# A change to a kernel

A Trainium2 kernel in Tile. Each change is traced through the code before it is run; then its result is given, and at the end why.

## The inputs

From the reference program:

~~~python
D_MODEL = 1024
BATCH = 1
SEQ = 2048
DEPTH = 1
ATTN_HEADS = 8
ATTN_KV_HEADS = 2
ATTN_HEAD_DIM = 64
WINDOW = 128
DN_HEADS = 4
DN_KEY_DIM = 128
DN_VALUE_DIM = 128
CONV_WIDTH = 4
CHUNK = 64
D_FF = 4 * D_MODEL
LN_EPS = 1e-5
RMS_EPS = 1e-6
DEEPNORM_ALPHA = (2 * DEPTH) ** 0.25
DEEPNORM_BETA = (8 * DEPTH) ** -0.25
ATTN_Q_W = ATTN_HEADS * ATTN_HEAD_DIM
ATTN_KV_W = ATTN_KV_HEADS * ATTN_HEAD_DIM
DN_QK_W = DN_HEADS * DN_KEY_DIM
DN_V_W = DN_HEADS * DN_VALUE_DIM
DN_CONV_W = 2 * DN_QK_W + DN_V_W
GATE_W = 2 * D_MODEL
SPLIT_POINTS = (
    ATTN_Q_W,
    ATTN_Q_W + ATTN_KV_W,
    ATTN_Q_W + 2 * ATTN_KV_W,
    ATTN_Q_W + 2 * ATTN_KV_W + DN_CONV_W,
    ATTN_Q_W + 2 * ATTN_KV_W + DN_CONV_W + DN_V_W,
    ATTN_Q_W + 2 * ATTN_KV_W + DN_CONV_W + DN_V_W + DN_HEADS,
    ATTN_Q_W + 2 * ATTN_KV_W + DN_CONV_W + DN_V_W + 2 * DN_HEADS,
)
IN_WIDTH = ATTN_Q_W + 2 * ATTN_KV_W + DN_CONV_W + DN_V_W + 2 * DN_HEADS + GATE_W
_drawn_inputs = setup_inputs
def setup_inputs(seed: int = 0) -> dict:
    key = jax.random.key(seed)
    ks = jax.random.split(key, 16)
    f32 = jnp.float32
    x = jax.random.normal(ks[0], (BATCH, SEQ, D_MODEL), f32)
    w_in = jax.random.normal(ks[1], (DEPTH, D_MODEL, IN_WIDTH), f32) * D_MODEL ** -0.5
    conv_w = jax.random.normal(ks[2], (DEPTH, CONV_WIDTH, DN_CONV_W), f32) * CONV_WIDTH ** -0.5
    attn_sinks = jax.random.normal(ks[3], (DEPTH, ATTN_HEADS), f32) * 0.5
    dn_a_log = jnp.log(jax.random.uniform(ks[4], (DEPTH, DN_HEADS), f32, 1.0, 16.0))
    dt = jnp.exp(jax.random.uniform(ks[5], (DEPTH, DN_HEADS), f32, float(np.log(1e-3)), float(np.log(1e-1))))
    dn_dt_bias = dt + jnp.log(-jnp.expm1(-dt))
    dn_norm_w = 1.0 + 0.02 * jax.random.normal(ks[6], (DEPTH, DN_VALUE_DIM), f32)
    w_attn_out = jax.random.normal(ks[7], (DEPTH, ATTN_Q_W, D_MODEL), f32) * ATTN_Q_W ** -0.5
    w_dn_out = jax.random.normal(ks[8], (DEPTH, DN_V_W, D_MODEL), f32) * DN_V_W ** -0.5
    w_out = jax.random.normal(ks[9], (DEPTH, D_MODEL, D_MODEL), f32) * (D_MODEL ** -0.5 * DEEPNORM_BETA)
    ln1_g = 1.0 + 0.02 * jax.random.normal(ks[10], (DEPTH, D_MODEL), f32)
    ln1_b = 0.02 * jax.random.normal(ks[11], (DEPTH, D_MODEL), f32)
    w_up = jax.random.normal(ks[12], (DEPTH, D_MODEL, D_FF), f32) * D_MODEL ** -0.5
    w_down = jax.random.normal(ks[13], (DEPTH, D_FF, D_MODEL), f32) * (D_FF ** -0.5 * DEEPNORM_BETA)
    ln2_g = 1.0 + 0.02 * jax.random.normal(ks[14], (DEPTH, D_MODEL), f32)
    ln2_b = 0.02 * jax.random.normal(ks[15], (DEPTH, D_MODEL), f32)
    return {"x": x, "w_in": w_in, "conv_w": conv_w, "attn_sinks": attn_sinks,
            "dn_a_log": dn_a_log, "dn_dt_bias": dn_dt_bias, "dn_norm_w": dn_norm_w,
            "w_attn_out": w_attn_out, "w_dn_out": w_dn_out, "w_out": w_out,
            "ln1_g": ln1_g, "ln1_b": ln1_b, "w_up": w_up, "w_down": w_down,
            "ln2_g": ln2_g, "ln2_b": ln2_b}
def setup_inputs(seed=0):
    import zlib
    import numpy as np
    out = dict(_drawn_inputs(seed))
    spreads = {}
    factors = {'attn_sinks': 200.0,
     'dn_a_log': 3.529,
     'dn_norm_w': 26.677,
     'ln1_g': 2.793,
     'ln1_b': 2.695,
     'ln2_g': 23.622,
     'ln2_b': 23.582,
     'w_attn_out': 5.894}
    for name, (base, spread) in spreads.items():
        noise = np.random.default_rng([zlib.crc32(name.encode()), seed]).standard_normal(out[name].shape)
        drawn = base * np.exp(spread * noise) if base else spread * noise
        out[name] = __import__('jax').numpy.asarray(drawn.astype(out[name].dtype))
    for name, factor in factors.items():
        out[name] = (out[name] * factor).astype(out[name].dtype)
    return out
~~~

## The kernel

This version passes the check below. Parts that the changes do not touch are left out, as marked.

~~~python
from contextlib import ExitStack, nullcontext
import concourse.bass as bass
import concourse.tile as tile
from concourse import mybir
from concourse._compat import with_exitstack
from concourse.masks import make_identity
F32 = mybir.dt.float32
F32R = mybir.dt.float32r
AF = mybir.ActivationFunctionType
ALU = mybir.AluOpType
PSUM = bass.MemoryType.PSUM
DRAM = bass.MemoryType.DRAM
P = 128
T = 2048
D = 1024
NK = D // P
TQ = 512
NQ = T // TQ
DFF = 4096
ALPHA = 2.0 ** 0.25
LN_EPS = 1e-5
EPS = 1e-6
NEG = -1e30
COL_AQ, COL_AK, COL_AV = 0, 512, 640
COL_DN, COL_DZ, COL_DB = 768, 2304, 2816
COL_GA, COL_GB = 2824, 3848
def bc(ap, n):
    return ap.unsqueeze(2).to_broadcast([ap.shape[0], ap.shape[1], n])
def bc_mid(ap, n):
    return ap.unsqueeze(1).to_broadcast([ap.shape[0], n, ap.shape[1]])
def flat(ap):
    return ap.rearrange("p a b -> p (a b)")
@with_exitstack
def hybrid_layer(ctx: ExitStack, tc: tile.TileContext, x, w_in, conv_w, sinks, a_log, dt_bias, norm_w,
                 w_attn, w_dn, w_out, ln1_g, ln1_b, w_up, w_down, ln2_g, ln2_b, out):
    nc = tc.nc
    V, A, G, PE = nc.vector, nc.scalar, nc.gpsimd, nc.tensor
    x = x[0]
    out = out[0]
    w_in, w_attn, w_dn, w_out, w_up, w_down = (w[0] for w in (w_in, w_attn, w_dn, w_out, w_up, w_down))
    uid = [0]
    def new(pool, shape, tag, bufs, dt=F32):
        uid[0] += 1
        name = f"{tag}_{uid[0]}"
        n = 1
        for s_ in shape[1:]:
            n *= s_
        if n < 64 and pool in tiny:
            pool = tiny[pool]
        if pool in offchip or n % 32 == 0:
            return pool.tile(shape, dt, tag=tag, name=name, bufs=bufs)
        t = pool.tile([shape[0], -(-n // 32) * 32], dt, tag=tag, name=name, bufs=bufs)[:, 0:n]
        if len(shape) == 2:
            return t
        names = "abc"[0:len(shape) - 1]
        return t.rearrange(f"p ({' '.join(names)}) -> p {' '.join(names)}", **dict(zip(names, shape[1:])))
    offchip = []
    tiny = {}
    dram = ctx.enter_context(tc.tile_pool(name="dram", bufs=1, space=DRAM))
# ... lines 60 to 62 left out
    tg_d = [new(dram, [P, 2 * NK, TQ], f"tg{q}", 1) for q in range(NQ)]
    x1_d = [new(dram, [P, D], f"x1{t}", 1) for t in range(T // P)]
    def pool(stack, name, **kw):
        p_ = stack.enter_context(tc.tile_pool(name=name, bufs=1, reuse_waits="tile", **kw))
        if kw:
            offchip.append(p_)
        return p_
# ... lines 70 to 74 left out
    WB = 2
    NG = 5
    H_EVAC, H_CONV, H_GRAM, H_BI = 6, 36, 12, 300
    H_INV, H_R, H_VN, H_ST = 11, 8, 8, 8
    H_S, H_T, H_O, H_A0, H_X = 24, 20, 10, 100, 3
    HP = 600
    BI = V
    ST = nc.gpsimd
    BO = nc.sync
    LO = V
# ... lines 85 to 87 left out
    def split(raw, hi, lo, lo_eng=None):
        A.activation(hi, raw, AF.Copy)
        (lo_eng or V).tensor_tensor(lo, raw, hi, ALU.subtract)
    wpools = [wpool]
    turn = [0]
    def raw_tile(shape):
        return new(wpools[turn[0] % len(wpools)], [P] + shape, "w", 3 * WB)
    def weights(src, shape, lo_eng=None, load=None):
        raw = raw_tile(shape)
        wp = wpools[turn[0] % len(wpools)]
        turn[0] += 1
        hi = new(wp, [P] + shape, "w", 3 * WB, F32R)
        lo = new(wp, [P] + shape, "w", 3 * WB, F32R)
        with tc.high_priority(offset=HP):
            if load is None:
                nc.sync.dma_start(raw, src)
            else:
                load(raw)
            split(raw, hi, lo, lo_eng)
        return hi, lo
    def acc_bank(shape=(P, TQ)):
        return new(pj, list(shape), "pj", 2)
    def rows(t0):
        return x[t0:t0 + P, :]
    def product(pp, wh, wl, xh, xl, nk, k0=0):
        n = 0
        for k in range(nk):
            for a, b in ((wh, xh), (wh, xl), (wl, xh)):
                PE.matmul(pp, lhsT=a[:, k0 + k, :], rhs=b[k // 4][:, k % 4, :], start=n == 0, stop=n == 3 * nk - 1)
                n += 1
    with ExitStack() as st:
# ... lines 119 to 127 left out
        def start(gen, wait=0):
            streams.append([gen, wait])
        def tick():
            for s_ in list(streams):
# ... lines 132 to 142 left out
        def drive(*fills):
            for fill in fills:
                for n in fill:
                    for _ in range(n):
                        tick()
        def drain():
            n = 0
            while streams:
                tick()
                n += 1
                assert n < 100000
# ... lines 154 to 173 left out
        def only(*gens):
            for gen in gens:
                for n in gen:
                    yield n
# ... lines 178 to 180 left out
        def load_db():
            nc.sync.dma_start(wdb_raw, w_in[:, COL_DB:COL_DB + 8].rearrange("(k p) c -> p k c", p=P))
            split(wdb_raw, wdb[:, :, 0:8], wdb[:, :, 8:16])
        def decay_half(dbp, xt_, kh):
            for k in range(4 * kh, 4 * kh + 4):
                for n in range(2):
                    PE.matmul(dbp, lhsT=wdb[:, k, :], rhs=xt_[n][kh][:, k % 4, :], start=k == 0 and n == 0, stop=k == 7 and n == 1)
                    yield 1
# ... lines 189 to 239 left out
        junk = new(sb, [P, P], "junk", 1)
        for q in range(NQ):
            xh, xl = xn
            done = {}
            def count(key):
                done[key] = done.get(key, 0) + 1
            def reached(key, n):
                return lambda: done.get(key, 0) >= n
# ... lines 248 to 268 left out
            def small(tag, bufs=1):
                return new(sb, [P, 4, 4], tag, bufs)
            def bank(shape=(P, 4, P)):
                return new(ps, list(shape), "d", 4)
            def t2(dt=F32):
                return new(sb, [P, 4, P], "t2", 6, dt)
# ... lines 275 to 278 left out
            def decay_proj():
                yield from decay_half(dbp0, (xh, xl), 1)
                start(decay(dbp0), 6)
                yield 1
# ... lines 283 to 342 left out
            def token_major(src):
                tp = bank()
                for c in range(4):
                    PE.transpose(tp[:, c, :], src[:, c, :], ident)
                return tp
            def key(h, which):
                dst = kq[:, h, :, which * P:which * P + P]
                def later():
                    tp = token_major(dst)
                    ssum = (ssk, ssq)[which]
                    for c in range(4):
                        A.activation(junk, tp[:, c, :], AF.Square, accum_out=ssum[:, c, h:h + 1])
                    if which == 0:
                        V.tensor_tensor(kd[:, :, h, :], tp, bc(kdec[:, :, h], P), ALU.mult)
                    count("qk")
                    return
                    yield
                def evac(pp):
                    conv((4, 0)[which] + h, dst, pp)
                    start(later(), H_CONV)
                return proj(COL_DN + ((4, 0)[which] + h) * P, evac, LO if which and h < 2 else G)
            def value(h):
                def later(vf):
                    tp = token_major(vf)
                    V.tensor_tensor(vs[:, :, h, :], tp, bc(vsc[:, :, h], P), ALU.mult)
                    count("v")
                    return
                    yield
                def evac(pp):
                    vf = new(sb, [P, 4, P], "vf", 1)
                    conv(8 + h, vf, pp)
                    start(later(vf), H_CONV)
                return proj(COL_DN + (8 + h) * P, evac, LO)
# ... lines 376 to 384 left out
                def halves(c, hp):
                    src = kq[:, 2 * hp:2 * hp + 2, c, :]
                    hi, lo = (t2(F32R).rearrange("p (h w) t -> p h (w t)", h=2) for _ in range(2))
                    split(src, hi, lo, V)
                    return hi, lo
# ... lines 390 to 458 left out
            def four(lhsT, rhs):
                r = bank()
                for h in range(4):
                    PE.matmul(r[:, h, :], lhsT=lhsT(h), rhs=rhs(h), start=True, stop=True)
                return r
# ... lines 464 to 505 left out
            def scan():
                nonlocal state
                yield reached("v", 4)
                for c in range(4):
# ... lines 510 to 531 left out
                    state = new(sb, [P, 4, P], "state", 2)
                    if s_old is not None:
                        for h in range(4):
                            V.scalar_tensor_tensor(state[:, h, :], s_old[:, h, :], egl[:, c, h:h + 1], sp[:, h, :], ALU.mult, ALU.add)
                    else:
                        V.tensor_copy(state, sp)
                    op = four(lambda h: at[:, c, h, :], lambda h: vn[:, h, :])
                    if s_old is not None:
                        V.tensor_tensor(o, op, o, ALU.add)
                    else:
                        V.tensor_copy(o, op)
                    sso = new(sb, [P, 4], "sso", 2)
                    for h in range(4):
                        A.activation(junk, o[:, h, :], AF.Square, accum_out=sso[:, h:h + 1])
                    V.scalar_tensor_tensor(sso, sso, 1.0 / P, eqc[:, c, :], ALU.mult, ALU.add)
                    ro = new(sb, [P, 4], "ro", 2)
# ... lines 548 to 553 left out
            def gate(h):
                def later(dz):
                    otp = bank()
                    for c in range(4):
                        PE.transpose(otp[:, c, :], vs[:, c, h, :], ident)
                    V.scalar_tensor_tensor(dz, flat(otp), nw[:, 0:1], dz, ALU.mult, ALU.mult)
                    ST.dma_start(yb_d[q][:, h, :], dz)
                    return
                    yield
                def evac(pp):
                    th = new(late, [P, TQ], "th", 1)
                    A.activation(th, pp, AF.Tanh, scale=0.5)
                    dz = new(late, [P, TQ], "dz", 2)
                    V.scalar_tensor_tensor(dz, th, 1.0, pp, ALU.add, ALU.mult)
                    start(later(dz), reached("on", 1))
                return proj(COL_DZ + h * P, evac)
            def merge_gate(m):
                def evac(pp):
                    tg = new(late, [P, TQ], "tg", 2)
                    A.activation(tg, pp, AF.Tanh, scale=0.5)
                    ST.dma_start(tg_d[q][:, m, :], tg)
                return proj(COL_GA + m * P, evac)
            def keys_evac(pp):
# ... lines 577 to 580 left out
                for j in range(2):
                    src = pp[64 * j:64 * j + 64, :]
                    own = slice(64 * j, 64 * j + 64)
                    oth = slice(64 - 64 * j, 128 - 64 * j)
                    A.activation(kh_all[own, j, P:], src, AF.Copy)
                    A.activation(kh_all[oth, j, P:], src, AF.Copy)
# ... lines 587 to 589 left out
                def later(vf):
                    vtp = new(ps, [P, 4, P], "at", 2)
                    for c in range(4):
                        PE.transpose(vtp[:, c, :], vf[:, c, :], ident)
                    for j in range(2):
                        src = vtp[:, :, 64 * j:64 * j + 64]
                        hi = v_all[:, 1:5, j, 64 * j:64 * j + 64]
                        A.activation(hi, src, AF.Copy)
                        V.tensor_tensor(v_all[:, 1:5, j, 64 - 64 * j:128 - 64 * j], src, hi, ALU.subtract)
                    count("av")
                    return
                    yield
# ... lines 602 to 605 left out
            def query(i):
                def evac(pp):
                    qs_ = new(sb, [P, 2, TQ], "qs", 4, F32R)
                    for hh in range(2):
                        own = slice(64 * hh, 64 * hh + 64)
                        oth = slice(64 - 64 * hh, 128 - 64 * hh)
                        A.activation(qs_[own, hh, :], pp[own, :], AF.Copy, scale=-0.125)
                        V.scalar_tensor_tensor(qs_[oth, hh, :], pp[own, :], -0.125, qs_[own, hh, :], ALU.mult, ALU.subtract)
                    qtiles[i] = qs_
                return proj(COL_AQ + i * P, evac)
            def attend(par):
                yield reached("av", 1)
                yield reached("gram", 1)
                yield (H_A0 if q < NQ - 1 else 20) + par * (H_S + H_T + H_O) // 2
                for i in range(4):
                    j = i // 2
                    yield lambda: i in qtiles
                    yield H_EVAC
                    qs_ = qtiles[i]
                    jr = slice(64 * j, 64 * j + 64)
                    jo = slice(64 - 64 * j, 128 - 64 * j)
                    for n in range(par, 4, 2):
                        qsl = slice(n * P, (n + 1) * P)
                        ksl = slice(n * P, n * P + 256)
                        sp = new(ps, [P, 2, 256], "at", 2)
                        for hh in range(2):
                            PE.matmul(sp[:, hh, :], lhsT=qs_[:, hh, qsl], rhs=kh_all[:, j, ksl], start=True, stop=False)
                            PE.matmul(sp[:, hh, :], lhsT=qs_[:, hh, qsl], rhs=kl_all[:, j, ksl], start=False, stop=True)
                        pr = new(sb, [P, 2, P + 1], "pr", 2)
                        G.tensor_copy(pr[:, :, P], nsink[:, 2 * i:2 * i + 2])
                        mx = new(sb, [P, 6], "mx", 2)
                        first = q == 0 and n == 0
                        A.activation(pr[:, :, 0:P], sp[:, :, P:], AF.Copy)
                        if first:
                            none = new(sb, [P, 2, P], "ot", 2)
                            G.memset(none, -NEG)
                        V.copy_predicated(pr[:, :, 0:P], later_key, none if first else sp[:, :, 0:P])
                        V.tensor_reduce(mx[:, 0:2], pr, mybir.AxisListType.X, ALU.min)
                        for hh in range(2):
# ... lines 645 to 655 left out
                        parts = [(own, n + 1)]
                        if not first:
                            prev = new(sb, [P, 2, 2, P], "ptl", 2, F32R)
                            G.affine_select(r4(prev), r4(own), [[0, 4], [-1, P]], ALU.is_gt, 0.0, 0, 1)
# ... lines 660 to 664 left out
                        for t, kb in parts:
                            for s_ in range(2):
                                PE.matmul(flat(op), lhsT=v_all[:, kb, j, :], rhs=flat(t[:, s_]), start=m == 0, stop=m == 2 * len(parts) - 1)
                                m += 1
                        ot = new(sb, [P, 2, P], "ot", 2)
# ... lines 670 to 674 left out
            def matrices():
                yield reached("decay", 1)
                yield from decay_matrices()
            def delta():
                yield reached("qk", 8)
                yield reached("dec", 4)
                yield 4
                yield from gram()
            first = key(0, 1)
            if q == 0:
                start(transpose_x(0, 1, xn), 3)
                for _ in range(12):
                    next(first)
                    tick()
                drain()
# ... lines 690 to 696 left out
            fills += [query(0), query(1)] + [value(h) for h in range(4)]
            mg = [merge_gate(m) for m in range(2 * NK)]
            fills += mg[0:NG] + [query(2), query(3)] + mg[NG:]
            fills += [gate(h) for h in range(4)]
            if q + 1 < NQ:
                xn = ([], [])
                drive(*fills[:-2])
                for f in fills[-2:]:
                    n = 0
                    while n < 12:
                        for _ in range(next(f)):
                            tick()
                        n += 1
# ... lines 710 to 712 left out
                drive(decay_half(dbp0, xn, 0))
            else:
                drive(*fills)
            drain()
# ... lines 717 to 720 left out
    lnpool = pool(ctx, "lnpool")
    lnt = pool(ctx, "lnt")
    offchip.append(lnt)
    wpools[:] = [wpool, wpool2]
    x1t_d = [new(dram, [P, 2, 2, 4, TQ], f"x1t{s}", 1) for s in range(2)]
    xsum_d = [new(dram, [P, 4, 4 * TQ], f"xsum{s}", 1) for s in range(2)]
    def slot(dt=F32R):
        t = new(wpools[turn[0] % 2], [P, 2, TQ], "w", 3 * WB, dt)
        turn[0] += 1
        return t
    def xslot(i, shape=(2, 4, TQ), dt=F32R):
        p_ = (xpool2, xpool2, xpool, xpool, xpool3, xpool3, xpool3)[i]
        return new(p_, [P] + list(shape), f"x{i}", 1, dt)
    rall = new(rpool, [P, 4, D], "r", 1)
    rn = [0]
    def row_tile():
        rn[0] += 1
        return rall[:, (rn[0] - 1) % 4, :]
    def layer_norm(*args, **kw):
        for _ in norm_steps(*args, **kw):
            pass
    def norm_steps(r, gt, bt_, mh, dst, stats=None, halves=False):
        if stats is None:
            stats = new(lnt, [P, 2, 6], "bn", 2)
            for i in range(2):
                V.bn_stats(stats[:, i, :], r[:, i * 512:(i + 1) * 512])
        mv = new(lnt, [P, 2], "mv", 2)
        V.bn_aggr(mv, stats.rearrange("p a b -> p (a b)"))
        rs = new(lnt, [P, 1], "rs", 2)
        V.tensor_scalar(rs, mv[:, 1:2], LN_EPS, None, ALU.add)
        G.tensor_tensor(rs, rs, mh, ALU.pow)
        yield
        parts = [slice(0, 512), slice(512, 1024)] if halves else [slice(0, D)]
        for c in parts:
            V.scalar_tensor_tensor(r[:, c], r[:, c], mv[:, 0:1], gt[:, c], ALU.subtract, ALU.mult)
        for c in parts:
            V.scalar_tensor_tensor(r[:, c], r[:, c], rs, bt_[:, c], ALU.mult, ALU.add)
            (nc.sync if halves else ST).dma_start(dst[:, c], r[:, c])
    def block_sums(t):
        G.tensor_tensor(t[:, 0], t[:, 1], t[:, 0], ALU.subtract)
        G.tensor_tensor(t[:, 1], t[:, 3], t[:, 1], ALU.subtract)
        yield
        G.tensor_tensor(t[:, 3], t[:, 3], t[:, 0], ALU.subtract)
        G.tensor_tensor(t[:, 2], t[:, 2], t[:, 3], ALU.subtract)
    def x_sums(s, tile_, n):
        for c in range(4 * TQ // n):
            cs = slice(c * n, c * n + n)
            t = tile_(c)
            G.dma_start(t, x1t_d[s].rearrange("p a b k t -> p (a b) (k t)")[:, :, cs])
            yield
            yield from block_sums(t)
            ST.dma_start(xsum_d[s][:, :, cs], t)
            yield
    SEVEN = (("A11", "B11", "X"), ("S1", "T1", "Z"), ("S2", "T2", "X"), ("A12", "B21", "Y"),
             ("S3", "T3", "X"), ("S4", "B22", "Z"), ("A22", "T4", "X"))
    LEFT = [a for a, _, _ in SEVEN]
    RIGHT = [b for _, b, _ in SEVEN]
    HOME = {"B11": 0, "T1": 1, "T2": 2, "T3": 3, "B21": 4, "B22": 5, "T4": 6}
    SUMS = {"T1": 0, "T3": 1, "T4": 2, "T2": 3}
    def x_source(s, name):
        if name in SUMS:
            return xsum_d[s][:, SUMS[name], :]
        return x1t_d[s][:, int(name[1]) - 1, int(name[2]) - 1].rearrange("p k t -> p (k t)")
    def x_half(s, i, hf, dst, raw):
        name = RIGHT[i]
        cs = slice(hf * D, hf * D + D)
        nc.sync.dma_start(raw, x_source(s, name)[:, cs])
        yield
        if hf == 0:
# ... lines 790 to 796 left out
    def x_operand(s, name, dst, raws, q, rest=0):
# ... lines 798 to 800 left out
        dst[name] = (hi, lo)
        parts = [(raw, slice(i * D, i * D + D)) for i, raw in enumerate(raws)]
        for raw, cs in parts:
            q.dma_start(raw, src[:, cs])
# ... lines 805 to 807 left out
        for raw, cs in parts:
            A.activation(hi[:, cs], raw, AF.Copy)
        yield
        for raw, cs in parts:
            V.tensor_tensor(lo[:, cs], raw, hi[:, cs], ALU.subtract)
    def run(steps):
        for _ in steps:
            pass
    xops = [{}, {}]
    norms = []
    gt = new(lnpool, [P, D], "lng", 1)
    bt_ = new(lnpool, [P, D], "lnb", 1)
    mh = new(lnt, [P, 24], "mh", 1)[:, 0:1]
    new(lnt, [P, 8], "pad", 1)
    with ExitStack() as st:
        sb = pool(st, "b_sb")
        ps = pool(st, "b_ps", space=PSUM)
        def prepare(q):
            ys = []
            for i, src in enumerate((ya_d[q], yb_d[q])):
                t = xslot(2 * (q % 2) + i)
                yh, yl = t[:, 0], t[:, 1]
                for hf in range(2):
                    hs = slice(2 * hf, 2 * hf + 2)
                    raw = stage[:, 2 * i + hf]
                    if q == 0:
                        with tc.high_priority(offset=HP):
                            loads.append(nc.sync.dma_start(raw, src[:, hs, :]))
                    else:
                        G.dma_start(raw, src[:, hs, :])
                    split(raw, yh[:, hs, :], yl[:, hs, :])
                ys.append((yh, yl))
            return ys
        stage = xslot(5, (4, 2, TQ), F32)
        turned = []
        loads = []
        ready = prepare(0)
        V.memset(mh, -0.5)
        tgs = xslot(4, (8, TQ), F32)
        tgn = 0
        def turn_rows(r, t):
            s, th, tb = t // 8, t // 4 % 2, t % 4
            for kh in range(2):
                ps_ = acc_bank((P, 4, P))
                for k in range(4):
                    PE.transpose(ps_[:, k, :], r[:, (kh * 4 + k) * P:(kh * 4 + k + 1) * P], ident)
                xt = new(sb, [P, 4, P], "xt", 2)
                A.activation(xt, ps_, AF.Copy)
                G.dma_start(x1t_d[s][:, kh, th, :, tb * P:tb * P + P], xt)
        for q in range(NQ):
            t0 = q * TQ
            ys = ready
            lastq = q == NQ - 1
            mgh = xslot(6, (NK, TQ))
            mgl = new(sb, [P, NK, TQ], "mgl", 1, F32R)
            if q == NQ - 1:
                sums = x_sums(0, lambda c: stage[:, 2 * (c % 2):2 * (c % 2) + 2].rearrange("p a b t -> p (a b) t"), TQ)
            for m in range(NK):
                gates = []
                for i in range(2):
                    th = tgs[:, tgn % 6, :]
                    tgn += 1
                    lastg = G.dma_start(th, tg_d[q][:, i * NK + m, :])
                    gates.append(th)
                if q == 0 and m == 6:
                    with tc.issue_after(lastg.ins):
                        G.dma_start(gt, ln1_g[0].partition_broadcast(P))
                        G.dma_start(bt_, ln1_b[0].partition_broadcast(P))
                if m > 0 and norms:
                    r, t = norms.pop(0)
                    layer_norm(r, gt, bt_, mh, x1_d[t])
                    turned.append((r, t, m + 3))
                if turned and turned[0][2] <= m:
                    turn_rows(*turned.pop(0)[:2])
                if m == 4 and not lastq:
                    with tc.issue_after(lastg.ins):
                        ready = prepare(q + 1)
                if lastq:
                    next(sums, None)
                    next(sums, None)
                ms = slice(m * P, (m + 1) * P)
                def load_y(raw):
                    wa = w_attn.rearrange("(j t d) c -> j d t c", j=2, t=4)
                    for j in range(2):
                        nc.sync.dma_start(raw[64 * j:64 * j + 64, 0:4, :], wa[j][:, :, ms])
                    nc.sync.dma_start(raw[:, 4:8, :], w_dn[:, ms].rearrange("(k p) c -> p k c", p=P))
                with (tc.issue_after(loads[-1].ins) if q == 0 and m >= 2 else nullcontext()):
                    wh, wl = weights(None, [NK, P], load=load_y)
                for i in range(2):
                    yh, yl = ys[i]
                    pp = new(ps, [P, TQ], "b", 6)
                    product(pp, wh, wl, [yh], [yl], 4, 4 * i)
                    V.scalar_tensor_tensor(gates[i], gates[i], 1.0, pp, ALU.add, ALU.mult)
                V.tensor_tensor(gates[0], gates[0], gates[1], ALU.add)
                A.activation(mgh[:, m, :], gates[0], AF.Copy, scale=0.5)
                V.scalar_tensor_tensor(mgl[:, m, :], gates[0], 0.5, mgh[:, m, :], ALU.mult, ALU.subtract)
            while turned:
                turn_rows(*turned.pop(0)[:2])
            early = iter(("B11", "T1", "T2", "T3", "B21")) if lastq else iter(())
            ne = 0
            if lastq:
                for _ in sums:
                    pass
            rt = []
            for tb in range(4):
                r = row_tile()
                with tc.issue_after(lastg.ins):
                    G.dma_start(r, rows(t0 + tb * P))
                rt.append(r)
            with tc.manual_schedule(engines={V.engine, A.engine}) if lastq else nullcontext():
                def out_weights(n):
                    ch, kk = divmod(n, 4)
                    cs = slice(ch * 512, ch * 512 + 512)
                    return weights(w_out[kk * 256:kk * 256 + 256, cs].rearrange("(k p) c -> p k c", p=P), [2, 512])
                ready_w = [out_weights(0), out_weights(1)]
                begun = []
                for ch in range(2):
                    cs = slice(ch * 512, ch * 512 + 512)
                    accs = [new(ps, [P, 512], "b", 6) for _ in range(4)]
                    for kk in range(4):
                        wh, wl = ready_w.pop(0)
                        if ch * 4 + kk + 2 < 8:
                            ready_w.append(out_weights(ch * 4 + kk + 2))
                        for steps in begun:
                            run(steps)
                        begun = []
                        name = next(early, None)
                        if name:
                            with tc.issue_after(lastg.ins):
                                begun.append(x_operand(0, name, xops[0], [flat(stage[:, 2 * (ne % 2) + i]) for i in range(2)], G))
                                next(begun[0])
                            ne += 1
                        for tb in range(4):
                            ts_ = slice(tb * P, tb * P + P)
                            for k in range(2):
                                kg = 2 * kk + k
                                for n, (a, b) in enumerate(((mgh, wh), (mgh, wl), (mgl, wh))):
                                    PE.matmul(accs[tb], lhsT=a[:, kg, ts_], rhs=b[:, k, :], start=kg == 0 and n == 0, stop=kg == 7 and n == 2)
                    for tb in range(4):
                        V.scalar_tensor_tensor(rt[tb][:, cs], rt[tb][:, cs], ALPHA, accs[tb], ALU.mult, ALU.add)
            for tb in range(4):
                norms.append((rt[tb], q * 4 + tb))
    NG = DFF // TQ
    NP = DFF // 256
# ... lines 952 to 956 left out
    def up_weights(p, dst):
        r = [slot(F32) for _ in range(2)]
        for i in range(2):
            c0 = p * 256 + i * P
            nc.sync.dma_start(r[i].rearrange("p a (k c) -> p (a k) c", c=P), w_up[:, c0:c0 + P].rearrange("(k p) c -> p k c", p=P))
        a11, a12, a21, a22 = r[0][:, 0, :], r[0][:, 1, :], r[1][:, 0, :], r[1][:, 1, :]
        raw = {}
        def hi(name, src):
            t = slot()
            dst[name] = (t[:, 0, :], t[:, 1, :])
            raw[name] = src
            A.activation(t[:, 0, :], src, AF.Copy)
        def lo(name):
            h, l = dst[name]
            V.tensor_tensor(l, raw[name], h, ALU.subtract)
# ... lines 972 to 999 left out
    BEFORE = 6
    def down_sums():
        jobs = [(g, k, slice(ch * 256, ch * 256 + 256)) for g in range(NG) for k in range(2) for ch in range(2)]
        def load(g, k, cs):
            t = row_tile().rearrange("p (n c) -> p n c", n=4)
            for i in range(2):
                src = w_down[g * TQ + k * 256 + i * P:g * TQ + k * 256 + i * P + P, :]
                G.dma_start(t[:, 2 * i:2 * i + 2, :], src.rearrange("p (j c) -> p j c", j=2)[:, :, cs])
            return t
        ready_t = None
        for i, (g, k, cs) in enumerate(jobs):
            t = ready_t or load(g, k, cs)
            yield
            steps = block_sums(t)
            next(steps)
            yield
            ready_t = load(*jobs[i + 1]) if BEFORE <= i < len(jobs) - 1 else None
            run(steps)
            ST.dma_start(wsum_d[g][:, :, k, cs], t)
            yield "turn" if i == BEFORE - 1 else None
    def late_rows(r0):
        xin = row_tile()
# ... lines 1022 to 1026 left out
        for kh in range(2):
# ... lines 1028 to 1032 left out
            yield
    def hidden(g, tq, dst):
        s, u = tq // 2, tq % 2
        def load(i):
            n = min(2, len(LEFT) - i)
            raw = slot(F32)
            nc.sync.dma_start(raw[:, 0:n], h_d[g][s][:, u, i:i + n].rearrange("p n k c -> p n (k c)"))
            return raw
        def hi(i):
            h, l = slot(), slot()
            for n in range(2):
                dst[LEFT[i + n]] = (h[:, n, :], l[:, n, :])
            A.activation(h, raw, AF.Copy)
            return h, l
        def lo(parts):
            V.tensor_tensor(parts[1], raw_, parts[0], ALU.subtract)
        raw = load(0)
        yield
        yield
        parts, raw_ = hi(0), raw
        raw = load(2)
        yield
        lo(parts)
        yield
        parts, raw_ = hi(2), raw
        raw = load(4)
        yield
        lo(parts)
        yield
        parts, raw_ = hi(4), raw
        raw = load(6)
        yield
        lo(parts)
# ... lines 1066 to 1074 left out
    def down_operand(g, i, dst, raw):
        name = RIGHT[i]
        o = dn[0] % 8
        dn[0] += 1
        while len(dx) <= o // 2:
            dx.append(xslot(len(dx), (2, 2, 2, TQ)))
        t = dx[o // 2][:, o % 2]
        dst[name] = (t[:, 0], t[:, 1])
        if name in SUMS:
            nc.sync.dma_start(raw, wsum_d[g][:, SUMS[name]])
        else:
            nc.sync.dma_start(raw, wd[g][int(name[1]) - 1][int(name[2]) - 1])
        yield
        yield
        A.activation(t[:, 0], raw, AF.Copy)
        yield
        V.tensor_tensor(t[:, 1], raw, t[:, 0], ALU.subtract)
        yield
    def side_work():
        rest = list(norms)
        for r, t in rest:
            steps = norm_steps(r, gt, bt_, mh, x1_d[t])
            next(steps)
            yield
            yield
            run(steps)
            yield
            yield
# ... lines 1103 to 1108 left out
    ENGINES = {e.engine for e in (V, A, G, nc.sync)}
    bops, hops = {}, {}
    ahead = []
    def go_on():
        for steps in list(ahead):
            if next(steps, ahead) is ahead:
                ahead.remove(steps)
    with ExitStack() as st:
        sb = pool(st, "u_sb")
        st.enter_context(tc.manual_schedule(engines=ENGINES))
        all_wops, loaded = [{}], []
        def load_up(n):
            all_wops.append({})
            loaded.append(up_weights(n % NP, all_wops[-1]))
            next(loaded[-1])
        run(up_weights(0, all_wops[0]))
        load_up(1)
        for name in ("B22", "T4"):
            ahead.append(x_operand(0, name, xops[0], [flat(slot(F32)) for _ in range(2)], nc.sync, 2))
        go_on()
        side = side_work()
        part = None
        halves, places = [], []
        BEGIN = [1, 2, 2, 3, 3, 4, 5, 5, 6, 7, 8, 9, 10, 11]
        def turn_half(at):
            h = at + 4
            if h == 0:
                assert part == "turn"
                places.extend([row_tile() for _ in range(4)] + [new(lnpool, [P, D], name, 1) for name in ("lng", "lnb")])
            halves.append(x_half(1, h // 2, h % 2, xops[1], places[h % 6]))
            next(halves[-1])
        after = []
        for s in range(2):
            xo = xops[s]
            for p in range(NP):
                wo = all_wops.pop(0)
                turn_over = s == 0 and p == NP - 1
                final = s == 1 and p == NP - 1
                banks = {b: new(fps, [P, TQ], b, 2) for b in "XYZ"}
                kept, h = {}, {}
                g, k2 = p // 2, p % 2
                def tile_c():
                    return new(sb, [P, TQ], "c", 11)
                def keep(name, bank):
                    kept[name] = tile_c()
                    A.activation(kept[name], bank, AF.Copy)
                def out_block(name, bank, other):
                    c = h[name] = tile_c()
                    if other is None:
                        A.activation(c, bank, AF.Relu)
                    else:
                        V.tensor_tensor(c, bank, kept[other], ALU.add)
                        A.activation(c, c, AF.Relu)
                    A.activation(c, c, AF.Square)
                def storing(g=g, s=s, k2=k2):
                    def store(name, t):
                        nc.sync.dma_start(h_d[g][s][:, :, LEFT.index(name), k2, :], t.rearrange("p (u c) -> p u c", u=2))
                    return store
                store = storing()
                def h_sums(h=h, store=store, eng=G if turn_over else V):
                    s1 = tile_c()
                    eng.tensor_tensor(s1, h["A21"], h["A22"], ALU.add)
# ... lines 1171 to 1180 left out
                    yield
                for n, (a, b, bank) in enumerate(SEVEN):
                    dst = banks[bank]
                    ah, al = wo[a]
                    if b not in xo:
                        go_on()
                    bh, bl = xo[b]
                    first = n in (0, 1, 3)
                    for k in range(4):
                        ks = slice(k * P, k * P + P)
                        xs = slice(k * TQ, k * TQ + TQ)
                        for m, (l, r) in enumerate(((ah, bh), (ah, bl), (al, bh))):
                            PE.matmul(dst, lhsT=l[:, ks], rhs=r[:, xs], start=first and k == 0 and m == 0,
                                      stop=k == 3 and m == 2, skip_group_check=not first)
                    for steps in after:
                        next(steps, None)
                    at = (s * NP + p - (NP - 1)) * 7 + n
                    for _ in range(BEGIN.count(at)):
                        ahead.append(halves.pop(0))
                    go_on()
                    if n == 0:
                        ahead.append(hidden(0, 0, hops) if final else loaded.pop(0))
                        if final:
                            next(ahead[-1])
                    if n == 6 and s * NP + p + 2 < 2 * NP:
                        load_up(s * NP + p + 2)
                    if n == 0:
# ... lines 1208 to 1213 left out
                        out_block("A11", dst, "P1")
                        store("A11", h["A11"])
                    elif n == 4:
                        out_block("A22", dst, "P5")
                        store("A22", h["A22"])
                    elif n == 5:
                        out_block("A21", dst, "U2")
                    else:
                        out_block("A12", dst, None)
                        store("A12", h["A12"])
                        after = [h_sums()]
                    if -4 <= at < 10:
                        turn_half(at)
                    if at >= 13 and not final:
                        next(side, None)
                        next(side, None)
                    elif part != "turn" and n < 6:
                        part = next(side)
                    if final:
                        if n == 0:
                            lnc = [new(lnpool, [P, D], "lng", 1), new(lnpool, [P, D], "lnb", 1)]
                        for i in {0: (0, 1), 3: (2, 3), 6: (4, 5)}.get(n, ()):
                            ahead.append(down_operand(0, i, bops, lnc[i % 2].rearrange("p (k c) -> p k c", k=2)))
                            next(ahead[-1])
                if final:
                    for steps in after:
                        run(steps)
        assert next(side, None) is None
    fstack.close()
    with ExitStack() as st:
        sb = pool(st, "d_sb")
        ps = pool(st, "d_ps", space=PSUM)
        st.enter_context(tc.manual_schedule(engines=ENGINES))
        acc = {}
        def tiles_of(tq):
            return [8 * (tq // 2) + 4 * half + 2 * (tq % 2) + j for half in range(2) for j in range(2)]
        def load_acc(tq):
            big = acc[tq] = xslot(3 + tq, (4, D), F32) if tq else new(rpool, [P, 4, D], "r", 1)
            for i, t in enumerate(tiles_of(tq)):
                (nc.sync if tq else G).dma_start(big[:, i, :], x1_d[t])
        touched = set()
        def add(tq, half, ch, bank):
            dst = acc[tq][:, 2 * half:2 * half + 2, ch * TQ:ch * TQ + TQ]
            V.scalar_tensor_tensor(dst, dst, 1.0 if (tq, half, ch) in touched else ALPHA, bank, ALU.mult, ALU.add)
            touched.add((tq, half, ch))
        def norm_out(r, t, end):
            junk = new(sb, [P, D], "dr", 5)
            st_ = new(lnt, [P, 4], "st", 4)
            A.activation(junk, r, AF.Copy, accum_out=st_[:, 0:1])
            yield
            V.tensor_scalar(st_[:, 1:2], st_[:, 0:1], -1.0 / D, None, ALU.mult)
            V.scalar_tensor_tensor(junk, r, st_[:, 1:2], gt, ALU.add, ALU.mult)
            A.activation(r, r, AF.Square, bias=st_[:, 1:2], accum_out=st_[:, 2:3])
            yield
            V.tensor_scalar(st_[:, 3:4], st_[:, 2:3], 1.0 / D, LN_EPS, ALU.mult, ALU.add)
            G.tensor_tensor(st_[:, 3:4], st_[:, 3:4], mh, ALU.pow)
            yield
            if end:
                V.scalar_tensor_tensor(r, junk, st_[:, 3:4], bt_, ALU.mult, ALU.add)
                nc.sync.dma_start(out[t * P:t * P + P, :], r)
                return
            A.activation(junk, junk, AF.Copy, scale=st_[:, 3:4])
            yield
            G.tensor_tensor(r, junk, bt_, ALU.add)
            ST.dma_start(out[t * P:t * P + P, :], r)
            yield
        load_acc(0)
        for g in range(NG):
            bo = bops
            bops = {}
            last = g == NG - 1
            if g == 2:
                gt = new(lnpool, [P, D], "lng", 1)
                nc.sync.dma_start(gt, ln2_g[0].partition_broadcast(P))
                bt_ = new(lnpool, [P, D], "lnb", 1)
                nc.sync.dma_start(bt_, ln2_b[0].partition_broadcast(P))
            for tq in range(4):
                ho = hops
                hops = {}
                end = last and tq == 3
                tl = tiles_of(tq)
                banks = {"X": new(ps, [P, 2, TQ], "X", 2), "Y": new(ps, [P, 2, TQ], "Y", 1), "Z": new(ps, [P, 2, TQ], "Z", 1)}
                stats = [new(lnt, [P, 2, 6], f"bl{j}", 1) for j in range(2)] if end else None
                for n, (a, b, bank) in enumerate(SEVEN):
                    if a not in ho or b not in bo:
                        go_on()
                    ah, al = ho[a]
                    bh, bl = bo[b]
                    first = n in (0, 1, 3)
                    dst = banks[bank]
                    for j in range(2):
                        for k in range(2):
                            ks = slice(k * 256 + j * P, k * 256 + j * P + P)
                            for m, (l, r) in enumerate(((ah, bh), (ah, bl), (al, bh))):
                                PE.matmul(dst[:, j], lhsT=l[:, ks], rhs=r[:, k], start=first and k == 0 and m == 0,
                                          stop=k == 1 and m == 2, skip_group_check=not first)
                    go_on()
                    if n == 0 and not end:
                        ahead.append(hidden(g + (tq + 1) // 4, (tq + 1) % 4, hops))
                        next(ahead[-1])
                    add(tq, *((0, 0), (1, 1), (0, 1), (0, 0), (1, 1), (0, 1), (1, 0))[n], dst)
                    if g == 0 and tq < 3 and n == 1:
                        load_acc(tq + 1)
                    if last and n == 5:
                        ahead += [norm_out(acc[tq][:, j, :], tl[j], end) for j in range(2)]
                    if end and n == 4:
                        for j in range(2):
                            V.bn_stats(stats[j][:, 1, :], acc[tq][:, 2 + j, TQ:])
                    if last and n == 6:
                        for j in range(2):
                            r, t = acc[tq][:, 2 + j, :], tl[2 + j]
                            if end:
                                V.bn_stats(stats[j][:, 0, :], r[:, 0:TQ])
                                ahead.append(norm_steps(r, gt, bt_, mh, out[t * P:t * P + P, :], stats[j], True))
                            else:
                                ahead.append(norm_out(r, t, end))
                    if g == 0 and tq == 0 and n == 0:
                        ahead.append(down_operand(0, 6, bo, new(sb, [P, 2, TQ], "dr", 5)))
                        next(ahead[-1])
                    if not last:
                        i = 0 if (tq, n) == (1, 3) else n + 1 if tq == 3 and n < 6 else None
                        if i is not None:
                            ahead.append(down_operand(g + 1, i, bops, new(sb, [P, 2, TQ], "dr", 5)))
                            next(ahead[-1])
        while ahead:
            go_on()
_INS = ["x", "w_in", "conv_w", "attn_sinks", "dn_a_log", "dn_dt_bias", "dn_norm_w", "w_attn_out", "w_dn_out", "w_out",
        "ln1_g", "ln1_b", "w_up", "w_down", "ln2_g", "ln2_b"]
_OUTS = [((1, 2048, 1024), "float32")]
def kernel(**inputs):
    import numpy as _np
    import concourse.bacc as _bacc
    import concourse.tile as _tile
    from concourse import mybir as _mybir
    from concourse.bass_utils import run_bass_kernel_spmd as _run
    nc = _bacc.Bacc("TRN2", target_bir_lowering=False, num_devices=1)
    arrays, args = {}, []
    for name in _INS:
        a = _np.ascontiguousarray(inputs[name])
        arrays[f"in_{name}_dram"] = a
        args.append(nc.dram_tensor(f"in_{name}_dram", a.shape, _mybir.dt.from_np(a.dtype), kind="ExternalInput").ap())
    for i, (shape, dtype) in enumerate(_OUTS):
        dt = _mybir.dt.from_np(_np.dtype(dtype))
        args.append(nc.dram_tensor(f"out_{i}_dram", shape, dt, kind="ExternalOutput").ap())
    with _tile.TileContext(nc) as tc:
        hybrid_layer(tc, *args)
    r = _run(nc, [arrays], core_ids=[0])
    got = tuple(r.results[0][f"out_{i}_dram"] for i in range(len(_OUTS)))
    return got[0]
~~~

## The check

Each version is built for the chip and then run in the instruction-level simulator with its race detector on. The run must end, and the outputs must be finite and agree with the reference within bounds. A version can fail by a data race, a semaphore race, a deadlock, NaN or inf, wrong values, a read of memory that it has not written, or a refusal by the build. The simulator fills memory that was never written with NaN and refuses most reads of bytes that still belong to an earlier tile. Tile gives a tile its slot at its first write; tiles of one tag take their slots in the order in which the code first writes them, while other ready work may be reordered; a deadlock over slots is found when the kernel is built.

## Change 1, to the kernel above

~~~diff
--- before.py
+++ after.py
@@ -1256,7 +1256,7 @@
             dst = acc[tq][:, 2 * half:2 * half + 2, ch * TQ:ch * TQ + TQ]
             V.scalar_tensor_tensor(dst, dst, 1.0 if (tq, half, ch) in touched else ALPHA, bank, ALU.mult, ALU.add)
             touched.add((tq, half, ch))
-        def norm_out(r, t, end):
+        def norm_out(r, t):
             junk = new(sb, [P, D], "dr", 5)
             st_ = new(lnt, [P, 4], "st", 4)
             A.activation(junk, r, AF.Copy, accum_out=st_[:, 0:1])
@@ -1268,15 +1268,12 @@
             V.tensor_scalar(st_[:, 3:4], st_[:, 2:3], 1.0 / D, LN_EPS, ALU.mult, ALU.add)
             G.tensor_tensor(st_[:, 3:4], st_[:, 3:4], mh, ALU.pow)
             yield
-            if end:
-                V.scalar_tensor_tensor(r, junk, st_[:, 3:4], bt_, ALU.mult, ALU.add)
-                nc.sync.dma_start(out[t * P:t * P + P, :], r)
-                return
             A.activation(junk, junk, AF.Copy, scale=st_[:, 3:4])
             yield
             G.tensor_tensor(r, junk, bt_, ALU.add)
             ST.dma_start(out[t * P:t * P + P, :], r)
             yield
+        norms_ = []
         load_acc(0)
         for g in range(NG):
             bo = bops
@@ -1293,7 +1290,7 @@
                 end = last and tq == 3
                 tl = tiles_of(tq)
                 banks = {"X": new(ps, [P, 2, TQ], "X", 2), "Y": new(ps, [P, 2, TQ], "Y", 1), "Z": new(ps, [P, 2, TQ], "Z", 1)}
-                stats = [new(lnt, [P, 2, 6], f"bl{j}", 1) for j in range(2)] if end else None
+                stats = [new(lnt, [P, 2, 6], f"bl{j}", 1) for j in range(4)] if end else None
                 for n, (a, b, bank) in enumerate(SEVEN):
                     if a not in ho or b not in bo:
                         go_on()
@@ -1314,19 +1311,18 @@
                     add(tq, *((0, 0), (1, 1), (0, 1), (0, 0), (1, 1), (0, 1), (1, 0))[n], dst)
                     if g == 0 and tq < 3 and n == 1:
                         load_acc(tq + 1)
-                    if last and n == 5:
-                        ahead += [norm_out(acc[tq][:, j, :], tl[j], end) for j in range(2)]
-                    if end and n == 4:
+                    rows_ = [acc[tq][:, j, :] for j in range(4)]
+                    if last and not end and n >= 5:
+                        ahead += [norm_out(rows_[2 * (n - 5) + j], tl[2 * (n - 5) + j]) for j in range(2)]
+                    if end and n >= 3:
                         for j in range(2):
-                            V.bn_stats(stats[j][:, 1, :], acc[tq][:, 2 + j, TQ:])
-                    if last and n == 6:
-                        for j in range(2):
-                            r, t = acc[tq][:, 2 + j, :], tl[2 + j]
-                            if end:
-                                V.bn_stats(stats[j][:, 0, :], r[:, 0:TQ])
-                                ahead.append(norm_steps(r, gt, bt_, mh, out[t * P:t * P + P, :], stats[j], True))
-                            else:
-                                ahead.append(norm_out(r, t, end))
+                            half, ch = ((0, 0), (1, 1), (0, 1), (1, 0))[n - 3]
+                            V.bn_stats(stats[2 * half + j][:, ch, :], rows_[2 * half + j][:, ch * TQ:ch * TQ + TQ])
+                    if end and n >= 5:
+                        for j in range(2 * (n - 5), 2 * (n - 5) + 2):
+                            t = tl[j]
+                            norms_.append(norm_steps(rows_[j], gt, bt_, mh, out[t * P:t * P + P, :], stats[j], True))
+                            next(norms_[-1])
                     if g == 0 and tq == 0 and n == 0:
                         ahead.append(down_operand(0, 6, bo, new(sb, [P, 2, TQ], "dr", 5)))
                         next(ahead[-1])
@@ -1335,8 +1331,9 @@
                         if i is not None:
                             ahead.append(down_operand(g + 1, i, bops, new(sb, [P, 2, TQ], "dr", 5)))
                             next(ahead[-1])
-        while ahead:
-            go_on()
+        assert not ahead
+        for steps in norms_:
+            run(steps)
 _INS = ["x", "w_in", "conv_w", "attn_sinks", "dn_a_log", "dn_dt_bias", "dn_norm_w", "w_attn_out", "w_dn_out", "w_out",
         "ln1_g", "ln1_b", "w_up", "w_down", "ln2_g", "ln2_b"]
 _OUTS = [((1, 2048, 1024), "float32")]
~~~

### Trace

1. Hunks, in order.
 - `norm_out(r, t)`: the `end` parameter goes, and so does the branch that wrote `r` on V and stored it on `nc.sync`. Tags: "dr" (5 buffers), "st" (4).
 - `norms_ = []`: a host list, no memory.
 - `stats`: range(2) becomes range(4), so tags "bl2" and "bl3" are added in `lnt`, each [P, 2, 6].
 - The tail of the n loop: `norm_out` is appended only when `not end`. For `end`, `bn_stats` runs at n = 3..6, and four `norm_steps` go into `norms_`, each advanced once by `next`. Tags: "mv" (2), "rs" (2).
 - The end: `while ahead: go_on()` becomes `assert not ahead`, then `run(steps)` for each of the four.

2. `norm_out` without `end`. Does any caller still pass three arguments? The one remaining call is `norm_out(rows_[2 * (n - 5) + j], tl[2 * (n - 5) + j])`. At n = 5 it takes rows 0 and 1, at n = 6 rows 2 and 3. The order of `tiles_of` is half-major, then j, so index 2*half + j matches `big[:, i, :]`. The call and its indices agree.

3. Are the rows final when `norm_out` takes them? The adds by n are (0,0), (1,1), (0,1), (0,0), (1,1), (0,1), (1,0). Half 0 is touched last at n = 3 (ch 0) and n = 5 (ch 1), half 1 at n = 4 (ch 1) and n = 6 (ch 0). `add` is traced before the append, so half 0 at n = 5 and half 1 at n = 6 are complete.

4. `bn_stats` at `end`. The map is ((0,0), (1,1), (0,1), (1,0))[n-3].
 - n = 3 writes `stats[0]` and `stats[1]`, ch 0.
 - n = 4 writes `stats[2]` and `stats[3]`, ch 1.
 - n = 5 writes `stats[0]` and `stats[1]`, ch 1.
 - n = 6 writes `stats[2]` and `stats[3]`, ch 0.
 Each reads a 512-wide SBUF slice whose last add is the V instruction traced just before. Both entries of a `stats` tile are written before its `bn_aggr`: n = 5 for j = 0, 1 and n = 6 for j = 2, 3. No unwritten bytes are read there.

5. `assert not ahead`. Is anything left at the end?
 - `norm_out` now has five yields, so it leaves `ahead` on its sixth next. The pair appended at n = 6 of tq = 2 gets seven `go_on` calls in tq = 3, from n = 0 to n = 6, and is gone at n = 5. The pair from n = 5 gets one more.
 - `hidden` for tq = 3 is appended at tq = 2, n = 0 with one next. It gets six more there and seven in tq = 3, 14 in all. Seven yields are printed before the cut at 1066 to 1074, so it ends if at most six more are in the cut lines. Those lines are left out, and no guess is made.
 - `down_operand` has four yields, and the last one is appended at g = NG-2. It is long gone.
 Nothing printed trips the assertion.

6. Space. Two tiles of 48 bytes per partition are added in `lnt`. The total cannot be formed from the printed lines and the growth is small, so no sum is made.

7. The four `norm_steps`. The first part, run by `next(norms_[-1])`, traces:
 `mv = new(lnt, [P, 2], "mv", 2)`
 `V.bn_aggr(mv, ...)`
 `rs = new(lnt, [P, 1], "rs", 2)`
 `V.tensor_scalar(rs, mv[:, 1:2], LN_EPS, ...)`
 `G.tensor_tensor(rs, rs, mh, ALU.pow)`
 and then it yields. The second part reads `mv[:, 0:1]` in `V.scalar_tensor_tensor(r[:, c], r[:, c], mv[:, 0:1], gt[:, c], ...)` and `rs` in the next one. How many instances are open at once?

8. By hand. Call the instances a, b (n = 5) and c, d (n = 6).
 - n = 5: a's `bn_aggr` takes "mv" slot 0 and its `tensor_scalar` takes "rs" slot 0. b takes slot 1 of each. Both generators stop at the yield, with the last readers of `mv` and `rs` not yet traced.
 - n = 6: c's `bn_aggr` is the first write of a third "mv" tile. The tag has two slots, held by a and b.
 - a's `mv` is released only after its last accessor, the `scalar_tensor_tensor` with `mv[:, 0:1]`. That one is traced in `for steps in norms_: run(steps)`, after the whole loop.
 In code order on V the sequence is: aggr a, aggr b, stats at n = 6, aggr c, aggr d, then a's two readers. The aggr of c needs a slot that only a's or b's readers, further down the same engine's order, can free.

9. Could the scheduler lift a's readers above aggr c? They depend on a's `mv`, on `rs` after G's `pow`, on `gt` and on `r`, all ready by then, so a free scheduler could. But the block is entered with `st.enter_context(tc.manual_schedule(engines=ENGINES))`, and `ENGINES` holds V, A, G and `nc.sync`. By its name and by the staged generators around it, V's instructions keep the traced order there. Then aggr c stands in front of a's readers and waits for them. VectorE's queue is strict FIFO by the Trainium skill's tensor engine page, so nothing passes at run time either. The cycle is closed.

10. Did the earlier code hold more than two? Its tail appended only two `norm_steps` to `ahead`, and `go_on` advanced both once before either ran on: two slots, two tiles. `side_work` opens one at a time and runs it out. Four open at once is new, and neither "mv" nor "rs" got more buffers.

11. Does `tiny` change the count? `new` may swap the pool for a small one, but it passes the same `bufs=bufs`, so two slots remain. "rs" would jam in the same way: c's `tensor_scalar` is its third first write, and a's `rs` is read only in the tail.

12. The other places. "st" has four buffers and at most four `norm_out` are open (tq = 2, two at n = 5 and two at n = 6). "dr" has five buffers and needs four there. The final stores go through `nc.sync` with `halves=True`, on column slices of separate rows of `out`. No second fault is seen.

13. Weighing. The arithmetic and indices of the change hold, and the assertion appears to hold. The slot cycle on "mv" is met while the kernel is built and does not depend on data. The one doubt is whether `manual_schedule` pins V strictly to traced order. The forecast is a deadlock over slots, found by the build.

Verdict before the run: it deadlocks (chance of passing: 5 in 100).

### Result

The version deadlocked.

~~~text
DeadlockException: Deadlock detected!
Tile mv_3898_23876 (needed by I-23877, InstBNStatsAggregate from kernel.py::748) is waiting for a slot of tag 'mv' of pool 'lnt' (bufs=2); all of that tag's slots are held by mv_3894_23851, mv_3896_23856.
If the tiles on a line above must be live at the same time, raise bufs= for their tag or give some of them another tag.
  line 1355, in kernel: with _tile.TileContext(nc) as tc:
~~~

## Trying a fix

Step 8 found this fault: mv_3894 and mv_3896 are its a and b, mv_3898 its c, whose `bn_aggr` (I-23877) finds bufs=2 spent. Step 11 adds "rs". Both values need four places; the existing four-buffer "st" tag of [P, 4] supplies them.

~~~diff
--- before.py
+++ after.py
@@ -745,7 +745,7 @@
             for i in range(2):
                 V.bn_stats(stats[:, i, :], r[:, i * 512:(i + 1) * 512])
-        mv = new(lnt, [P, 2], "mv", 2)
-        V.bn_aggr(mv, stats.rearrange("p a b -> p (a b)"))
-        rs = new(lnt, [P, 1], "rs", 2)
+        mv = new(lnt, [P, 4], "st", 4)
+        V.bn_aggr(mv[:, 0:2], stats.rearrange("p a b -> p (a b)"))
+        rs = mv[:, 2:3]
         V.tensor_scalar(rs, mv[:, 1:2], LN_EPS, None, ALU.add)
         G.tensor_tensor(rs, rs, mh, ALU.pow)
~~~

Instances a to d each hold one "st" tile, four in all. The `norm_out` instances of tq = 2 last use theirs on their fourth `next`, at n = 3 of tq = 3 at the latest, before a writes at n = 5. Two tags leave `lnt`, so space should not grow. The message came at the exit of the context, so the assertion held. The remaining risk is a second fault behind the deadlock in the four deferred tails. Chance of passing: 90 in 100.

The patched version passed the check.

The run confirms that the build orders and the outputs pass; the patched version was not run on a chip. The patch cures the fault: all four instances keep their values, with the tails still deferred. It gives up the separate tags, so `norm_steps` and `norm_out` now draw on the same four "st" buffers, none to spare at the end. Raising bufs of both "mv" and "rs" would be another place to mend. The run reports no space total.

## Why change 1 failed

A tile's slot is free only after its last accessor. An instance of `norm_steps` keeps `mv` and `rs` across its `yield`, so its tags need a buffer for each open instance when the engine's order puts new first writes before the old readers. That rule comes from the code and the message. Before the change the tail opened two instances, and `side_work` ran each out before the next.

On a chip. The build stops while the instructions are being ordered, so no program exists and nothing reaches a chip.

The trace in hindsight. Step 8 decided it, and step 9 holds with it. Step 11 is right that "rs" would jam too, but wrong that a's `rs` is read only in the tail: `G.tensor_tensor(rs, rs, mh, ALU.pow)` reads it before the `yield`. Its last read is in the tail, so the step's conclusion stands.

Step 5 counts only the unconditional calls of `go_on()`. The branch `if a not in ho or b not in bo` may add calls, so 14 is a minimum and the step's conclusion stands. It rested partly on the left-out end of `hidden`; the patched version passes with `assert not ahead` in place, which settles it.

Step 9 inferred from the name and from the staged generators that `manual_schedule` pins V's order; the deadlock fits that guess.

To carry over. When a change opens more instances of a staged generator before finishing the first, count the tiles of each tag that are live across its `yield` against that tag's bufs, under the order in which the engine's instructions are kept.
